# A change to a kernel

A Trainium2 kernel in Tile for eight cores. Each change is traced through the code before it is run; then its result is given, and at the end why.

## The inputs

From the reference program:

~~~python
D_MODEL = 2048
BATCH = 1
SEQ = 512
DEPTH = 1
P_DIM = 256
CONV_CH = 1024
CONV_WIDTH = 31
ATTN_HEADS = 8
ATTN_HEAD_DIM = 64
ATTN_V_DIM = 2 * ATTN_HEAD_DIM
Q_BLOCK = 128
N_BRANCHES = 2
PEER_HEADS = 8
PEER_N_KEYS = 128
PEER_N_EXPERTS = PEER_N_KEYS * PEER_N_KEYS
PEER_KEY_DIM = 256
PEER_HALF = PEER_KEY_DIM // 2
PEER_TOPK = 16
TOKEN_BLOCK = 128
LN_EPS = 1e-5
ALPHA = (2.0 * DEPTH) ** 0.25
BETA = (8.0 * DEPTH) ** -0.25
COL_CONV = 2 * CONV_CH
COL_Q = ATTN_HEADS * 2 * ATTN_HEAD_DIM
COL_K = ATTN_HEADS * 2 * ATTN_HEAD_DIM
COL_V = ATTN_HEADS * ATTN_V_DIM
COL_GATE = N_BRANCHES * D_MODEL
IN_COLS = COL_CONV + COL_Q + COL_K + COL_V + COL_GATE
SPLITS = (COL_CONV, COL_CONV + COL_Q, COL_CONV + COL_Q + COL_K, COL_CONV + COL_Q + COL_K + COL_V)
kernel_name = "hybrid_conv_diffattn_peer_deepnorm"
~~~

The reference program's inputs, by name, type and shape, before any split over the cores:

~~~text
x: bfloat16 [1, 512, 2048]
p: bfloat16 [1, 1, 512, 256]
w_in: bfloat16 [1, 2048, 9216]
b_gate: bfloat16 [1, 4096]
conv_dw_w: bfloat16 [1, 31, 1, 1024]
conv_dw_b: bfloat16 [1, 1024]
conv_ln_g: bfloat16 [1, 1024]
conv_ln_b: bfloat16 [1, 1024]
conv_w_out: bfloat16 [1, 1024, 2048]
attn_lambda_q1: bfloat16 [1, 64]
attn_lambda_k1: bfloat16 [1, 64]
attn_lambda_q2: bfloat16 [1, 64]
attn_lambda_k2: bfloat16 [1, 64]
attn_subln_g: bfloat16 [1, 128]
attn_w_o: bfloat16 [1, 1024, 2048]
w_out: bfloat16 [1, 2048, 2048]
ln1_g: bfloat16 [1, 2048]
ln1_b: bfloat16 [1, 2048]
peer_w_q: bfloat16 [1, 2048, 2048]
peer_sub_keys: bfloat16 [1, 8, 2, 128, 128]
peer_u: bfloat16 [1, 16384, 2048]
peer_v: bfloat16 [1, 16384, 2048]
ln2_g: bfloat16 [1, 2048]
ln2_b: bfloat16 [1, 2048]
ple_w_proj: bfloat16 [1, 256, 2048]
ple_w_gate: bfloat16 [1, 2048, 2048]
ple_b_gate: bfloat16 [1, 2048]
~~~

## The kernel

This version passes the check below. Parts that the changes do not touch are left out, as marked.

~~~python
import math
import concourse.bass as bass
import concourse.tile as tile
from concourse import mybir
BF = mybir.dt.bfloat16
F16 = mybir.dt.float16
F32 = mybir.dt.float32
U32 = mybir.dt.uint32
ACT = mybir.ActivationFunctionType
ALU = mybir.AluOpType
AXX = mybir.AxisListType.X
GROUPS = [list(range(8))]
ALL = ("core_a", "core_b", "hbm")
ALPHA = 2.0 ** 0.25
LAM_INIT = 0.8 - 0.6 * math.exp(0.0)
EPS = 1e-5
KB = 1024
ND = 3
def input_shard_spec():
    return {
# ... lines 21 to 32 left out
        "ple_w_proj": (None, None, ALL),
        "ple_w_gate": (None, None, ALL),
        "ple_b_gate": (None, ALL),
    }
def kernel(tc, ins, outs):
    with tc.sbuf_pool(name="big", bufs=1) as big, tc.sbuf_pool(name="sm", bufs=1) as sm, \
            tc.psum_pool(name="ps", bufs=1) as psp:
        with tc.manual_schedule(engines={mybir.EngineType.SP, mybir.EngineType.PE}):
# ... lines 41 to 47 stand in the diff
            inc = cc.remote_dma_broadcast_einops(out, in_, remote_sem=cc.sems[0], **pat)
            cc.wait_inc(cc.sems[0], inc, acquire=[out])
    O_UT, O_W, O_A, O_B, O_C, O_E, O_US = 0, 48 * KB, 112 * KB, 128 * KB, 144 * KB, 160 * KB, 176 * KB
    def bt(shape, dt, name, off):
        return big.tile(shape, dt, name=name, offset=off)
    def mm_ps(name="mm", shape=(128, 512), dt=F32):
        return psp.tile(list(shape), dt, name=name, tag="mm", bufs=4)
    def tr_ps(shape, dt, name="tr"):
        return psp.tile(list(shape), dt, name=name, tag="tr", bufs=2)
    def sm_ps(shape, dt, name="smp"):
        return psp.tile(list(shape), dt, name=name, tag="smp", bufs=2)
    def ts(out, in0, s1, op0, s2=None, op1=ALU.bypass):
        return V.tensor_scalar(out=out, in0=in0, scalar1=s1, scalar2=s2, op0=op0, op1=op1)
    idb = sm.tile([128, 128], BF, name="idb")
    G.memset(idb[:], 0.0)
    G.affine_select(out=idb[:], in_=idb[:], compare_op=ALU.not_equal, fill=1.0, base=0, pattern=[[-1, 128]], channel_multiplier=1)
    xn = bt([128, 4, 2048], BF, "xn", O_A)
    def load_x(b):
# ... lines 66 to 71 stand in the diff
    lamv = sm.tile([128, 4, 64], BF, name="lamv")
    def load_small():
        for j, nm in ((0, "conv_dw_b"), (1, "conv_ln_g"), (2, "conv_ln_b"), (3, "attn_subln_g")):
            SY.dma_start(out=vecs[:, j:j + 1], in_=ins[nm][0].rearrange("(p o) -> p o", o=1))
        for j, nm in enumerate(("attn_lambda_q1", "attn_lambda_k1", "attn_lambda_q2", "attn_lambda_k2")):
            SY.dma_start(out=lamv[:, j, :], in_=ins[nm][0:1, :].to_broadcast([128, 64]))
        for br in range(2):
            SY.dma_start(
                out=vecs[:, 8 + 2 * br:10 + 2 * br],
                in_=ins["b_gate"][0, bass.ds(pid * 256 + 2048 * br, 256)].rearrange("(m p) -> p m", p=128),
            )
        for j, nm in ((4, "ln1_g"), (6, "ln1_b"), (12, "ple_b_gate")):
            SY.dma_start(out=vecs[:, j:j + 2], in_=ins[nm][0].rearrange("(m p) -> p m", p=128))
    w_in = ins["w_in"][0].rearrange("(k p) c -> p k c", p=128)
    wsl = {}
    woff = {"q": 16, "k": 20, "v": 24, "a": 28, "g": 32}
    for nm, c0 in (("a", 0), ("g", 1024), ("q", 2048), ("k", 3072), ("v", 4096)):
        t = bt([128, 16, 128], BF, "w" + nm, O_W + woff[nm] * KB)
        SY.dma_start(out=t[:], in_=w_in[:, :, bass.ds(pid * 128 + c0, 128)])
        wsl[nm] = t
        if nm == "a":
            load_x(2)
            load_x(3)
        if nm == "k":
            load_small()
    wgt = []
    for br in range(2):
        t = bt([128, 16, 256], BF, f"wgt{br}", O_W + (36 + 8 * br) * KB)
        SY.dma_start(out=t[:], in_=w_in[:, :, bass.ds(pid * 256 + (5120 + 2048 * br), 256)])
        wgt.append(t)
    def slot(i):
        return i * 4 * KB if i < 12 else O_US + (i - 12) * 4 * KB
# ... lines 104 to 108 left out
        SY.dma_start(out=us[:], in_=ins["peer_u"][0, bass.ds(pid * 2048 + i * 128, 128), :])
        us_tiles.append(us)
    xc = bt([128, 4, 256], BF, "xc", O_C + 4 * KB)
    SY.dma_start(out=xc[:], in_=ins["x"][0, :, bass.ds(pid * 256, 256)].rearrange("(b p) c -> p b c", p=128))
    keys = sm.tile([128, 2, 128], BF, name="keys")
    SY.dma_start(out=keys[:], in_=ins["peer_sub_keys"][0, 0].rearrange("c n d -> n c d"))
# ... lines 115 to 117 left out
    wq = bt([128, 16, 256], BF, "wqp", O_E + 8 * KB)
    load_us(0)
    load_us(1)
    SY.dma_start(out=cwo[:], in_=ins["conv_w_out"][0].rearrange("(k p) c -> p k c", p=128))
    SY.dma_start(out=awo[:], in_=ins["attn_w_o"][0].rearrange("(k p) c -> p k c", p=128))
    load_us(2)
    SY.dma_start(out=wout[:], in_=ins["w_out"][0].rearrange("(k p) c -> p k c", p=128))
    load_us(3)
    SY.dma_start(out=wq[:], in_=ins["peer_w_q"][0].rearrange("(k p) c -> p k c", p=128))
    for i in range(4, 14):
        load_us(i)
    idh = sm.tile([128, 128], F16, name="idh")
# ... lines 130 to 162 left out
    xT = bt([128, 16, 512], BF, "xT", O_W)
    pa = mm_ps("pa")
    pg = mm_ps("pg")
    def xtr(b):
        for hf in range(2):
# ... lines 168 to 171 left out
            dst = xT[:, hf * 8:hf * 8 + 8, b * 128:(b + 1) * 128]
# ... lines 173 to 193 left out
    diag = bt([128, 31, 128], BF, "diag", O_B)
    for w in range(31):
        ts(diag[:, w, :], idb[:], dwf[:, w:w + 1], ALU.mult)
    def proj(w, c0=0):
        p = mm_ps("pj")
        for k in range(16):
            T.matmul(p[:], lhsT=w[:, k, c0:c0 + 128], rhs=xT[:, k, :], start=(k == 0), stop=(k == 15))
        return p
    def rsqrt(out, x, n, name):
        y = sm.tile([128, n], F32, name="rsy" + name)
        t = sm.tile([128, n], F32, name="rst" + name)
        ts(t[:].bitcast(U32), x.bitcast(U32), 1, ALU.logical_shift_right)
        ts(y[:].bitcast(U32), t[:].bitcast(U32), -1.0, ALU.mult, float(0x5F3759DF), ALU.add)
        for it in range(2):
            V.tensor_mul(t[:], y[:], y[:])
            V.scalar_tensor_tensor(out=t[:], in0=t[:], scalar=-0.5, in1=x, op0=ALU.mult, op1=ALU.mult)
            V.scalar_tensor_tensor(out=out if it == 1 else y[:], in0=t[:], scalar=1.5, in1=y[:], op0=ALU.add, op1=ALU.mult)
    vf = sm.tile([128, 24], F32, name="vf")
    ls = sm.tile([128, 4], F32, name="ls")
    lt = bt([128, 2, 64], F32, "lt", O_C + 14 * KB)
    V.tensor_copy(vf[:, 0:12], vecs[:, 0:12])
    ts(vf[:, 12:14], vf[:, 1:3], 0.5, ALU.mult)
    ts(vf[:, 14:18], vf[:, 8:12], 0.5, ALU.mult)
    ts(vf[:, 18:19], vf[:, 3:4], 1.0 - LAM_INIT, ALU.mult)
    V.tensor_mul(lt[:], lamv[:, 0:4:2, :], lamv[:, 1:4:2, :])
    V.tensor_reduce(out=ls[:, 0:2], in_=lt[:], axis=AXX, op=ALU.add)
    S.activation(out=ls[:, 0:2], in_=ls[:, 0:2], func=ACT.Exp)
    V.tensor_sub(ls[:, 2:3], ls[:, 1:2], ls[:, 0:1])
    ts(ls[:, 3:4], ls[:, 2:3], -LAM_INIT, ALU.add)
    tg = bt([128, 512], F32, "tg", O_B + 8 * KB)
    S.activation(out=tg[:], in_=pg[:], func=ACT.Tanh, scale=0.5)
    hp = bt([128, 544], F16, "hp", O_B + 10 * KB)
    V.memset(hp[:, 0:30], 0.0)
    V.scalar_tensor_tensor(out=hp[:, 30:542], in0=tg[:], scalar=1.0, in1=pa[:], op0=ALU.add, op1=ALU.mult)
# ... lines 228 to 245 stand in the diff
            T.matmul(p[:], lhsT=e2f[:, 0, :], rhs=v, start=(i == 0), stop=False)
            T.matmul(p[:], lhsT=e2b[:, 1, :], rhs=q, start=False, stop=(i == len(pairs) - 1))
        st = bt([2, n], F32, "st" + name, off)
        V.tensor_copy(st[:], p[:])
        sg = bt([16, n], F32, "sg" + name, off + n * 4)
        send(sg[:], st[:], repeat="R p f -> S (R p) f")
        return sg
    def stats_tok(sg, nb, n, eps, name):
        p = sm_ps([128, nb, 2], F32, "tk")
        for b in range(nb):
            T.matmul(p[:, b, :], lhsT=sg[:, b * 128:(b + 1) * 128], rhs=sel2[:], start=True, stop=True)
        mv = sm.tile([128, 2, nb], F32, name="mv" + name)
        ts(mv[:].rearrange("p k b -> p b k"), p[:], 1.0 / n, ALU.mult)
        mr = sm.tile([128, 2, nb], F16, name="mr" + name)
        V.tensor_copy(mr[:, 0, :], mv[:, 0, :])
        var = sm.tile([128, nb], F32, name="var" + name)
        V.tensor_mul(var[:], mv[:, 0, :], mv[:, 0, :])
        V.tensor_sub(var[:], mv[:, 1, :], var[:])
        ts(var[:], var[:], 0.0, ALU.max, eps, ALU.add)
        rsqrt(mr[:, 1, :], var[:], nb, name)
        return mr
# ... lines 267 to 276 stand in the diff
    fac = sm.tile([128, 8], F32, name="fac")
    es = {}
    def scores(b):
        L = (b + 1) * 128
        for m in range(2):
            s = mm_ps("sc")
            r0 = 64 * m
            T.matmul(s[:, 0:L], lhsT=qT[r0:r0 + 64, b * 128:(b + 1) * 128], rhs=kT[r0:r0 + 64, 0:L], start=True, stop=False)
            T.matmul(s[:, 0:L], lhsT=ones[:], rhs=alr[:, 0:L], start=False, stop=False)
            T.matmul(s[:, b * 128:L], lhsT=idb[:], rhs=msk[:], start=False, stop=True)
            V.tensor_reduce(out=nmx[:, b, m:m + 1], in_=s[:, 0:L], axis=AXX, op=ALU.max)
            ts(nmx[:, b, m:m + 1], nmx[:, b, m:m + 1], -0.125, ALU.mult)
            e = bt([128, 512], F16, f"e{b}{m}", O_C + 8 * KB + (2 * (b % 2) + m) * KB)
            S.activation(out=e[:, 0:L], in_=s[:, 0:L], func=ACT.Exp, scale=0.125, bias=nmx[:, b, m:m + 1], accum_out=zs[:, b, m:m + 1])
            es[b, m] = e
    aws = {}
    def combine(b):
        L = (b + 1) * 128
        rz = fac[:, 2 * b:2 * b + 1]
        V.reciprocal(rz, zs[:, b, 1:2])
        V.scalar_tensor_tensor(out=rz, in0=rz, scalar=zs[:, b, 0:1], in1=ls[:, 3:4], op0=ALU.mult, op1=ALU.mult)
        aw = bt([128, 512], F16, f"aw{b}", O_B + 10 * KB)
        V.scalar_tensor_tensor(out=aw[:, 0:L], in0=es[b, 1][:, 0:L], scalar=rz, in1=es[b, 0][:, 0:L], op0=ALU.mult, op1=ALU.add)
        p = tr_ps([128, 4, 128], F16)
        for kb in range(b + 1):
            T.transpose(p[:, kb, :], aw[:, kb * 128:(kb + 1) * 128], idh[:])
        aT = bt([128, 4, 128], F16, f"aT{b}", O_B + 11 * KB)
        V.tensor_copy(aT[:, 0:b + 1, :], p[:, 0:b + 1, :])
        aws[b] = aT
# ... lines 306 to 316 stand in the diff
    scores(1)
    vn = bt([128, 4, 128], F16, "vn", O_B + 15 * KB)
    p = tr_ps([128, 4, 128], F16)
# ... lines 320 to 354 stand in the diff
        for hf in range(2):
            p = tr_ps([128, 8, 128], BF)
            for kk in range(8):
                k = hf * 8 + kk
                T.transpose(p[:, kk, :], us_tiles[i][:, k * 128:(k + 1) * 128], idb[:])
            if hf == 0 and not act:
                V.tensor_copy(ut[:, 0:8, :], p[:])
# ... lines 362 to 367 stand in the diff
    for b in range(4):
        S.activation(out=osc[:, b * 128:(b + 1) * 128], in_=po[:, b * 128:(b + 1) * 128], func=ACT.Square, scale=r0t[:, b:b + 1], accum_out=oss[:, b:b + 1])
    ts(oss[:], oss[:], 1.0 / 128.0, ALU.mult, EPS, ALU.add)
    rs = sm.tile([128, 4], F32, name="rso")
    rsqrt(rs[:], oss[:], 4, "o")
# ... lines 373 to 378 stand in the diff
    S.activation(out=th[:], in_=c32[:], func=ACT.Tanh, scale=vf[:, 12:13], bias=vf[:, 13:14])
    ts(c32[:], c32[:], vf[:, 12:13], ALU.mult, vf[:, 13:14], ALU.add)
# ... lines 381 to 394 stand in the diff
        for nm, w, g in (("yc", cwo, gc), ("ya", awo, go)):
            p = mm_ps(nm, (128, 2, 256))
            for m in range(2):
                for k in range(8):
                    T.matmul(p[:, m, :], lhsT=w[:, k, m * 128:(m + 1) * 128], rhs=g[:, k, t0:t0 + 256], start=(k == 0), stop=(k == 7))
            ps.append(p)
        m0 = bt([128, 2, 256], F32, f"m0{h}", O_C + 8 * KB)
        V.scalar_tensor_tensor(out=m0[:], in0=gt[:, 0:2, t0:t0 + 256], scalar=1.0, in1=ps[0][:], op0=ALU.add, op1=ALU.mult)
        m1 = bt([128, 2, 256], F32, f"m1{h}", O_C + 10 * KB)
        V.scalar_tensor_tensor(out=m1[:], in0=gt[:, 2:4, t0:t0 + 256], scalar=1.0, in1=ps[1][:], op0=ALU.add, op1=ALU.mult)
        mx = bt([128, 2, 256], F16, f"mx{h}", O_C + (12 + h) * KB)
        V.tensor_add(mx[:], m0[:], m1[:])
        mg = bt([128, 8, 2, 256], F16, f"mg{h}", O_B + 8 * KB * h)
        send(mg[:].rearrange("p r m t -> p r (m t)"), mx[:].rearrange("p m t -> p (m t)"), repeat="R p f -> S p R f")
        return mg
    def zmm(h, mg, mid=None):
        t0 = 256 * h
        zps = mm_ps("z", (128, 2, 256))
        for m in range(2):
            if m and mid:
                mid()
            for k in range(16):
                T.matmul(zps[:, m, :], lhsT=wout[:, k, m * 128:(m + 1) * 128], rhs=mg[:, k // 2, k % 2, :], start=(k == 0), stop=(k == 15))
        z2 = bt([128, 2, 256], F32, f"z2{h}", O_W + (36 + 2 * h) * KB)
        V.scalar_tensor_tensor(out=z2[:], in0=xcT[:, :, t0:t0 + 256], scalar=2.0 * ALPHA, in1=zps[:], op0=ALU.mult, op1=ALU.add)
        z16 = bt([128, 2, 256], F16, f"z16{h}", O_W + (40 + h) * KB)
        V.tensor_copy(z16[:], z2[:])
# ... lines 422 to 428 stand in the diff
        stats_bc(bc[:, 1, :], mr, 1, 2)
        V.tensor_tensor(out=z2[:], in0=z2[:], in1=bc[:, 0:1, :].to_broadcast([128, 2, 256]), op=ALU.subtract)
# ... lines 431 to 438 stand in the diff
    utr(1)
    z2A, zpA = zmm(0, mgA)
    utr(2)
    sgA = []
    z2B, zpB = zmm(1, mgB, lambda: sgA.append(stats_send(zpA, 256, "z0", O_W + 60 * KB)))
# ... lines 444 to 452 stand in the diff
    utr(7, True)
    Wall = bt([128, 16, 512], F16, "Wall", O_B)
    qpT = bt([128, 2, 512], F16, "qpT", O_A + 8 * KB)
    sc = bt([128, 4, 2, 128], F32, "scr", O_A)
    def qp(h):
# ... lines 458 to 464 stand in the diff
            p = sm_ps([128, 2, 128], F32, "sps")
            for c in range(2):
# ... lines 467 to 522 stand in the diff
    Vt = {}
    def load_v(i):
        Vt[i] = bt([128, 2048], BF, f"v{i}", O_W + vslot[i] * 4 * KB)
        SY.dma_start(out=Vt[i][:], in_=ins["peer_v"][0, i * 128:(i + 1) * 128, :])
    for i in range(16):
        load_v(i)
        if i == 3:
# ... lines 530 to 532 left out
    ixu = sm.tile([128, 4, 2, 16], U32, name="ixu")
    def top16(vals, idx, src, tmp):
        V.max(out=vals[:, 0:8], in_=src)
        V.max_index(out=idx[:, 0:8], in_max=vals[:, 0:8], in_values=src)
        V.match_replace(out=tmp, in_to_replace=vals[:, 0:8], in_values=src, imm_value=-3.0e38)
        V.max(out=vals[:, 8:16], in_=tmp)
        V.max_index(out=idx[:, 8:16], in_max=vals[:, 8:16], in_values=tmp)
    for b in range(4):
        for c in range(2):
            tmp = sm.tile([128, 128], F32, name="tk", tag="tk", bufs=2)
            top16(val[:, b, c, :], ixu[:, b, c, :], sc[:, b, c, :], tmp[:])
    cand = bt([128, 4, 16, 16], F32, "cand", O_A + 4 * KB)
    for b in range(4):
        V.tensor_tensor(
            out=cand[:, b, :, :],
            in0=val[:, b, 0, :].unsqueeze(2).to_broadcast([128, 16, 16]),
            in1=val[:, b, 1, :].unsqueeze(1).to_broadcast([128, 16, 16]),
            op=ALU.add,
# ... lines 551 to 558 left out
    pab = sm.tile([128, 2, 64], U32, name="pab")
    V.tensor_scalar(out=pab[:, 0, :], in0=posu[:].rearrange("p b k -> p (b k)"), scalar1=4, scalar2=None, op0=ALU.logical_shift_right)
    V.tensor_scalar(out=pab[:, 1, :], in0=posu[:].rearrange("p b k -> p (b k)"), scalar1=15, scalar2=None, op0=ALU.bitwise_and)
# ... lines 562 to 564 left out
    for c in range(2):
        mk = bt([128, 64, 16], F16, f"mk{c}", O_A + 10 * KB)
        V.tensor_tensor(
            out=mk[:],
            in0=pabh[:, c, :].unsqueeze(2).to_broadcast([128, 64, 16]),
            in1=io16[:, 0:16].unsqueeze(1).to_broadcast([128, 64, 16]),
            op=ALU.is_equal,
        )
        V.tensor_tensor(
            out=mk[:].rearrange("p (b k) a -> p b k a", b=4),
            in0=mk[:].rearrange("p (b k) a -> p b k a", b=4),
            in1=ixh[:, :, c, :].unsqueeze(2).to_broadcast([128, 4, 16, 16]),
            op=ALU.mult,
        )
        with nc.allow_low_precision(reason="sum of one nonzero index below 128, exact in fp16"):
            V.tensor_reduce(out=Lt[:, :, c, :], in_=mk[:].rearrange("p (b k) a -> p b k a", b=4), axis=AXX, op=ALU.add)
    eb = sm.tile([128, 4, 16], F32, name="eb")
    V.tensor_tensor(out=eb[:], in0=best[:], in1=best[:, :, 0:1].to_broadcast([128, 4, 16]), op=ALU.subtract)
    S.activation(out=eb[:], in_=eb[:], func=ACT.Exp)
    gz = sm.tile([128, 4], F32, name="gz")
    V.tensor_reduce(out=gz[:], in_=eb[:], axis=AXX, op=ALU.add)
    V.reciprocal(gz[:], gz[:])
    V.tensor_tensor(out=Lt[:, :, 2, :], in0=eb[:], in1=gz[:].unsqueeze(2).to_broadcast([128, 4, 16]), op=ALU.mult)
# ... lines 588 to 599 stand in the diff
        pl = sm_ps([16, 2, 3, 128], F16, "pl")
        for bb in range(2):
# ... lines 602 to 610 stand in the diff
    V.tensor_copy(Lf[:], Lr[:])
    Lw = sm.tile([128, 4, 16], F32, name="Lw")
    Grs = [bt([128, 8, 16, 16], F16, f"Gr{q}", O_E + 4 * KB * q) for q in range(4)]
    Gss = [bt([128, 8, 16, 16], F16, f"Gs{q}", O_A + 4 * KB * q if q < 2 else slot(8 + q)) for q in range(4)]
    def gbuild(t4):
        q, r4 = t4 // 4, t4 % 4
        oj = sm.tile([128, 4, 128], F16, name="oj", tag="oj", bufs=2)
        oi = sm.tile([128, 4, 128], F16, name="oi", tag="oi", bufs=2)
        p = sm_ps([128, 4, 128], F32, "gps")
        for u in range(4):
            t = t4 * 4 + u
            wt = Lf[:, 2, t:t + 1] if q < ND else Lw[:, q, t - 16 * q:t - 16 * q + 1]
            V.tensor_scalar(out=oj[:, u, :], in0=io16[:], scalar1=Lf[:, 1, t:t + 1], scalar2=None, op0=ALU.is_equal)
            V.tensor_scalar(out=oi[:, u, :], in0=io16[:], scalar1=Lf[:, 0, t:t + 1], scalar2=wt, op0=ALU.is_equal, op1=ALU.mult)
            T.matmul(p[:, u, :], lhsT=oj[:, u, :], rhs=oi[:, u, :], start=True, stop=True)
        S.copy(Gss[q][:].rearrange("p s i t -> p (s i) t")[:, :, r4 * 4:r4 * 4 + 4], p[:].rearrange("p u i -> p i u"))
        if r4 == 3:
            send(Grs[q][:].rearrange("p r i t -> p r (i t)"), Gss[q][:].rearrange("p s i t -> p s (i t)"), rearrange="R p S f -> S p R f")
    def wmul(q, n=2):
        w = Wall[:, :, q * 128:(q + 1) * 128].rearrange("p i (r t) -> p i r t", r=8)
        g = Grs[q][:].rearrange("p r i t -> p i r t")
        for c in range(n):
            sl = slice(c * 16 // n, (c + 1) * 16 // n)
            if q < ND:
# ... lines 635 to 637 left out
            else:
                S.copy(w[:, sl], g[:, sl])
# ... lines 640 to 643 left out
    def swap16(dst, src, name, mul=None):
        tp = sm.tile([128, 32], F32, name="tp" + name, tag="tp", bufs=2)
        V.transpose(out=tp[:], in_=src[:].rearrange("p r b -> p (r b)"))
        t0 = sm.tile([128, 16], F32, name="sw" + name, tag="sw", bufs=2)
        ts(t0[:], tp[:, 0:16], mk2[:, 0:1], ALU.mult)
        V.scalar_tensor_tensor(out=dst if mul is None else t0[:], in0=tp[:, 16:32], scalar=mk2[:, 1:2], in1=t0[:], op0=ALU.mult, op1=ALU.add)
# ... lines 650 to 655 left out
        V.scalar_tensor_tensor(out=i2[:], in0=li, scalar=128.0, in1=lj, op0=ALU.mult, op1=ALU.add)
# ... lines 657 to 665 left out
    def dot(n):
# ... lines 667 to 670 left out
        if k % 4 == 3:
            V.scalar_tensor_tensor(out=pr, in0=ug[:], scalar=1.0, in1=x1reps[q][:], op0=ALU.mult, op1=ALU.mult, accum_out=acc)
        else:
            V.tensor_tensor(out=pr, in0=ug[:], in1=x1reps[q][:], op=ALU.mult)
            S.activation(out=pr, in_=pr, func=ACT.Identity, accum_out=acc)
    def dots_end(q):
        h2 = sm.tile([128, 2, 16], F32, name=f"h2{q}", tag="i2", bufs=2)
        for c in range(2):
            S.activation(out=h2[:, c, :], in_=hgs[q][:], func=ACT.Gelu_apprx_tanh)
        swap16(Lw[:, q, :], h2, f"h{q}", Lf[:, 2, q * 16:q * 16 + 16])
    gidx(ND)
# ... lines 682 to 685 left out
    def hook(k):
# ... lines 687 to 690 left out
        if n == 57:
            for d in range(8):
                dot(d)
                gather(d + 8)
        if n >= 112 and n % 8 == 0:
            gbuild(n // 8 - 6)
    us_order = [11, 12, 13]
# ... lines 698 to 704 stand in the diff
        dot(d)
# ... lines 706 to 814 stand in the diff
        for m in range(2):
            T.transpose(po2[:, m * 128:(m + 1) * 128], ocs[b][:, m, :], idh[:])
        ob = sm.tile([128, 256], BF, name="ob", tag="ob", bufs=1)
# ... lines 818 to 831 stand in the diff
    gbuild(12)
    gbuild(13)
    ymm(1, 1)
    ln2_sum(0)
    gbuild(14)
    gbuild(15)
    ymm(1, 2)
# ... lines 839 to 856 left out
~~~

## The check

Each version is built for the chip and then run in the instruction-level simulator with its race detector on. The run must end, and the outputs must be finite and agree with the reference within bounds. A version can fail by a data race, a semaphore race, a deadlock, NaN or inf, wrong values, a read of memory that it has not written, or a refusal by the build. The simulator fills memory that was never written with NaN and refuses most reads of bytes that still belong to an earlier tile. Tile gives a tile its slot at its first write; tiles of one tag take their slots in the order in which the code first writes them, while other ready work may be reordered; a deadlock over slots is found when the kernel is built.

## Change 1, to the kernel above

~~~diff
--- before.py
+++ after.py
@@ -41,7 +41,6 @@
             _emit(tc, ins, outs, big, sm, psp)
 def _emit(tc, ins, outs, big, sm, psp):
     nc = tc.nc
-    pid = nc.partition_id()
     V, S, G, T, SY = nc.vector, nc.scalar, nc.gpsimd, nc.tensor, nc.sync
     def send(out, in_, **pat):
         with tc.collective(replica_groups=GROUPS, shared_outs=[out], sems=1) as cc:
@@ -66,6 +65,7 @@
         SY.dma_start(out=xn[:, b, :], in_=ins["x"][0, b * 128:(b + 1) * 128, :])
     load_x(0)
     load_x(1)
+    pid = nc.partition_id()
     dwr = sm.tile([31, 128], BF, name="dwr")
     S.dma_start(out=dwr[:], in_=ins["conv_dw_w"][0, :, 0, :])
     vecs = sm.tile([128, 14], BF, name="vecs")
@@ -228,18 +228,6 @@
     pq = proj(wsl["q"])
     qT = bt([128, 512], F16, "qT", O_B + 12 * KB)
     S.copy(qT[:], pq[:])
-    pc = mm_ps("pc")
-    for w in range(31):
-        T.matmul(pc[:], lhsT=diag[:, w, :], rhs=hp[:, w:w + 512], start=(w == 0), stop=(w == 30))
-    c32 = bt([128, 512], F32, "c32", O_B + 8 * KB)
-    S.activation(out=c32[:], in_=pc[:], func=ACT.Identity, bias=vf[:, 0:1])
-    c16 = bt([128, 512], F16, "c16", O_B + 4 * KB)
-    V.tensor_copy(c16[:], c32[:])
-    csq = bt([128, 512], BF, "csq", O_B + 5 * KB)
-    S.activation(out=csq[:], in_=c32[:], func=ACT.Square)
-    pk = proj(wsl["k"])
-    kT = bt([128, 512], F16, "kT", O_B + 13 * KB)
-    S.copy(kT[:], pk[:])
     def stats_send(pairs, n, name, off):
         p = sm_ps([2, n], F32, "st")
         for i, (v, q) in enumerate(pairs):
@@ -267,10 +255,43 @@
     def stats_bc(dst, mr, kind, nb):
         for b in range(nb):
             T.matmul(dst[:, b * 128:(b + 1) * 128], lhsT=mr[:, kind, b:b + 1].to_broadcast([128, 128]), rhs=idh[:], start=True, stop=True)
-    csg = stats_send([(c16[:], csq[:])], 512, "c", O_W + 60 * KB)
+    pk = proj(wsl["k"])
+    kT = bt([128, 512], F16, "kT", O_B + 13 * KB)
+    S.copy(kT[:], pk[:])
     pv = proj(wsl["v"])
     vT = bt([128, 512], F16, "vT", O_B + 14 * KB)
     S.copy(vT[:], pv[:])
+    fillq = []
+    def fill(n):
+        for _ in range(min(n, len(fillq))):
+            fillq.pop(0)()
+    conv = {}
+    def conv_step(w):
+        if w == 0:
+            conv["p"] = sm_ps([128, 512], F32, "pc")
+        T.matmul(conv["p"][:], lhsT=diag[:, w, :], rhs=hp[:, w:w + 512], start=(w == 0), stop=(w == 30))
+        if w == 30:
+            c32 = bt([128, 512], F32, "c32", O_B + 8 * KB)
+            S.activation(out=c32[:], in_=conv["p"][:], func=ACT.Identity, bias=vf[:, 0:1])
+            c16 = bt([128, 512], F16, "c16", O_B + 4 * KB)
+            V.tensor_copy(c16[:], c32[:])
+            csq = bt([128, 512], BF, "csq", O_B + 5 * KB)
+            S.activation(out=csq[:], in_=c32[:], func=ACT.Square)
+            conv["c"] = (c32, c16, csq)
+    for w in range(31):
+        fillq.append(lambda w=w: conv_step(w))
+    gt = bt([128, 4, 512], F16, "gt", O_C)
+    gps = {}
+    def gate_step(j, k):
+        br, m = j // 2, j % 2
+        if k == 0:
+            gps[j] = mm_ps("pj")
+        T.matmul(gps[j][:], lhsT=wgt[br][:, k, m * 128:(m + 1) * 128], rhs=xT[:, k, :], start=(k == 0), stop=(k == 15))
+        if k == 15:
+            S.activation(out=gt[:, j, :], in_=gps[j][:], func=ACT.Tanh, scale=0.5, bias=vf[:, 14 + j:15 + j])
+    for j in range(4):
+        for k in range(16):
+            fillq.append(lambda j=j, k=k: gate_step(j, k))
     zs = sm.tile([128, 4, 2], F32, name="zs")
     nmx = sm.tile([128, 4, 2], F32, name="nmx")
     oss = sm.tile([128, 4], F32, name="oss")
@@ -306,11 +327,6 @@
     def attend(b):
         for kb in range(b + 1):
             T.matmul(po[:, b * 128:(b + 1) * 128], lhsT=aws[b][:, kb, :], rhs=vn[:, kb, :], start=(kb == 0), stop=(kb == b))
-    gt = bt([128, 4, 512], F16, "gt", O_C)
-    def gate(j):
-        br, m = j // 2, j % 2
-        p = proj(wgt[br], m * 128)
-        S.activation(out=gt[:, j, :], in_=p[:], func=ACT.Tanh, scale=0.5, bias=vf[:, 14 + j:15 + j])
     go = bt([128, 8, 512], F16, "go", O_A + 8 * KB)
     gc = bt([128, 8, 512], F16, "gc", O_A)
     scores(0)
@@ -320,35 +336,6 @@
     for b in range(4):
         T.transpose(p[:, b, :], vT[:, b * 128:(b + 1) * 128], idh[:])
     V.tensor_copy(vn[:], p[:])
-    gate(0)
-    cmu = mm_ps("cmu")
-    crs = mm_ps("crs")
-    po = sm_ps([128, 512], F32, "po")
-    combine(0)
-    scores(2)
-    combine(1)
-    attend(0)
-    attend(1)
-    scores(3)
-    gate(1)
-    cmr = stats_tok(csg, 4, 1024.0, EPS, "c")
-    combine(2)
-    xcT = bt([128, 2, 512], BF, "xcT", O_W + 16 * KB)
-    p = tr_ps([128, 2, 512], BF)
-    for m in range(2):
-        for b in range(4):
-            T.transpose(p[:, m, b * 128:(b + 1) * 128], xc[:, b, m * 128:(m + 1) * 128], idb[:])
-    nc.any.tensor_copy(xcT[:], p[:])
-    attend(2)
-    combine(3)
-    keyT = sm.tile([128, 2, 128], BF, name="keyT")
-    p = tr_ps([128, 2, 128], BF)
-    for c in range(2):
-        T.transpose(p[:, c, :], keys[:, c, :], idb[:])
-    nc.any.tensor_copy(keyT[:], p[:])
-    attend(3)
-    stats_bc(cmu, cmr, 0, 4)
-    stats_bc(crs, cmr, 1, 4)
     uts = {}
     def utr(i, act=False):
         ut = bt([128, 16, 128], BF, f"ut{i}", slot(ut_slot[i]))
@@ -362,6 +349,24 @@
             else:
                 S.copy(ut[:, hf * 8:hf * 8 + 8, :], p[:])
         uts[i] = ut
+    fill(10)
+    po = sm_ps([128, 512], F32, "po")
+    combine(0)
+    scores(2)
+    fill(11)
+    combine(1)
+    attend(0)
+    scores(3)
+    fill(10)
+    combine(2)
+    attend(1)
+    fill(6)
+    c32, c16, csq = conv["c"]
+    csg = stats_send([(c16[:], csq[:])], 512, "c", O_W + 60 * KB)
+    combine(3)
+    attend(2)
+    fill(10)
+    attend(3)
     osc = bt([128, 512], F32, "osc", O_B)
     r0t = sm.tile([128, 4], F32, name="r0t")
     V.reciprocal(r0t[:], zs[:, :, 0])
@@ -373,6 +378,25 @@
     V.tensor_mul(rs[:], rs[:], r0t[:])
     on = bt([128, 4, 128], F16, "on", O_B + 2 * KB)
     V.tensor_tensor(out=on[:], in0=po[:].rearrange("p (b v) -> p b v", b=4), in1=rs[:].unsqueeze(2).to_broadcast([128, 4, 128]), op=ALU.mult)
+    fill(8)
+    cmr = stats_tok(csg, 4, 1024.0, EPS, "c")
+    xcT = bt([128, 2, 512], BF, "xcT", O_W + 16 * KB)
+    p = tr_ps([128, 2, 512], BF)
+    for m in range(2):
+        for b in range(4):
+            T.transpose(p[:, m, b * 128:(b + 1) * 128], xc[:, b, m * 128:(m + 1) * 128], idb[:])
+    nc.any.tensor_copy(xcT[:], p[:])
+    fill(6)
+    p = tr_ps([128, 4, 128], F16)
+    for b in range(4):
+        T.transpose(p[:, b, :], on[:, b, :], idh[:])
+    oT = bt([128, 512], F16, "oT", O_B + 3 * KB)
+    ts(oT[:], p[:].rearrange("p b v -> p (b v)"), vf[:, 18:19], ALU.mult)
+    send(go[:], oT[:], repeat="R p f -> S p R f")
+    cmu = mm_ps("cmu")
+    crs = mm_ps("crs")
+    stats_bc(cmu, cmr, 0, 4)
+    stats_bc(crs, cmr, 1, 4)
     V.tensor_sub(c32[:], c32[:], cmu[:])
     V.tensor_mul(c32[:], c32[:], crs[:])
     th = bt([128, 512], F32, "th", O_B + 6 * KB)
@@ -381,14 +405,12 @@
     cn = bt([128, 512], F16, "cn", O_C + 14 * KB)
     V.scalar_tensor_tensor(out=cn[:], in0=th[:], scalar=1.0, in1=c32[:], op0=ALU.add, op1=ALU.mult)
     send(gc[:], cn[:], repeat="R p f -> S p R f")
-    gate(2)
-    p = tr_ps([128, 4, 128], F16)
-    for b in range(4):
-        T.transpose(p[:, b, :], on[:, b, :], idh[:])
-    oT = bt([128, 512], F16, "oT", O_B + 3 * KB)
-    ts(oT[:], p[:].rearrange("p b v -> p (b v)"), vf[:, 18:19], ALU.mult)
-    send(go[:], oT[:], repeat="R p f -> S p R f")
-    gate(3)
+    keyT = sm.tile([128, 2, 128], BF, name="keyT")
+    p = tr_ps([128, 2, 128], BF)
+    for c in range(2):
+        T.transpose(p[:, c, :], keys[:, c, :], idb[:])
+    nc.any.tensor_copy(keyT[:], p[:])
+    fill(64)
     def branches(h):
         t0 = 256 * h
         ps = []
@@ -422,7 +444,7 @@
         zq = bt([128, 2, 256], BF, f"zq{h}", O_W + (42 + h) * KB)
         S.activation(out=zq[:], in_=z2[:], func=ACT.Square)
         return z2, [(z16[:, m, :], zq[:, m, :]) for m in range(2)]
-    x1T = bt([128, 2, 16, 256], F16, "x1T", O_C)
+    x1T = bt([128, 16, 512], F16, "x1T", O_C)
     def norm1(h, z2, mr):
         bc = mm_ps("bc", (128, 2, 256))
         stats_bc(bc[:, 0, :], mr, 0, 2)
@@ -431,8 +453,26 @@
         V.tensor_tensor(out=z2[:], in0=z2[:], in1=bc[:, 1:2, :].to_broadcast([128, 2, 256]), op=ALU.mult)
         x1c = bt([128, 2, 256], F16, f"x1c{h}", O_W + (44 + h) * KB)
         for m in range(2):
-            ts(x1c[:, m, :].rearrange("p (q r t) -> p r q t", q=4, r=4), z2[:, m, :].rearrange("p (r q t) -> p r q t", q=4, r=4), vf[:, 4 + m:5 + m], ALU.mult, vf[:, 6 + m:7 + m], ALU.add)
-        send(x1T[:, h].rearrange("p (r m) t -> p r (m t)", r=8), x1c[:].rearrange("p m t -> p (m t)"), repeat="R p f -> S p R f")
+            ts(x1c[:, m, :], z2[:, m, :], vf[:, 4 + m:5 + m], ALU.mult, vf[:, 6 + m:7 + m], ALU.add)
+        send(x1T[:, :, 256 * h:256 * h + 256].rearrange("p (r m) t -> p r m t", r=8), x1c[:], repeat="R p m t -> S p R m t")
+    pw = bt([128, 2, 256], BF, "pw", O_A + 2 * KB)
+    SY.dma_start(out=pw[:], in_=ins["ple_w_proj"][0].rearrange("(k p) c -> p k c", p=128))
+    pn = bt([128, 4, 256], BF, "pn", O_A)
+    SY.dma_start(out=pn[:], in_=ins["p"][0, 0].rearrange("(b p) c -> p b c", p=128))
+    pnT = bt([128, 2, 4, 128], BF, "pnT", O_A + 3 * KB)
+    eT = bt([128, 2, 512], F16, "eT", O_A + 14 * KB)
+    def ple_t():
+        p = tr_ps([128, 2, 4, 128], BF)
+        for k in range(2):
+            for b in range(4):
+                T.transpose(p[:, k, b, :], pn[:, b, k * 128:(k + 1) * 128], idb[:])
+        S.copy(pnT[:], p[:])
+    def ple_e():
+        for m in range(2):
+            p = sm_ps([128, 512], F32, "e")
+            for k in range(2):
+                T.matmul(p[:], lhsT=pw[:, k, m * 128:(m + 1) * 128], rhs=pnT[:, k].rearrange("p b t -> p (b t)"), start=(k == 0), stop=(k == 1))
+            S.mul(eT[:, m, :], p[:], 0.5)
     utr(0)
     mgA = branches(0)
     mgB = branches(1)
@@ -444,9 +484,11 @@
     mrA = stats_tok(sgA[0], 2, 2048.0, 4.0 * EPS, "z0")
     utr(3, True)
     sgB = stats_send(zpB, 256, "z1", O_W + 62 * KB)
+    ple_t()
     utr(4, True)
     norm1(0, z2A, mrA)
     mrB = stats_tok(sgB, 2, 2048.0, 4.0 * EPS, "z1")
+    ple_e()
     utr(5, True)
     norm1(1, z2B, mrB)
     utr(6, True)
@@ -458,7 +500,7 @@
         p = mm_ps("qp", (128, 2, 256))
         for c in range(2):
             for k in range(16):
-                T.matmul(p[:, c, :], lhsT=wq[:, k, c * 128:(c + 1) * 128], rhs=x1T[:, h, k, :], start=(k == 0), stop=(k == 15))
+                T.matmul(p[:, c, :], lhsT=wq[:, k, c * 128:(c + 1) * 128], rhs=x1T[:, k, 256 * h:256 * h + 256], start=(k == 0), stop=(k == 15))
         S.copy(qpT[:, :, 256 * h:256 * h + 256], p[:])
     def qs(h):
         for b in (2 * h, 2 * h + 1):
@@ -467,56 +509,49 @@
                 T.matmul(p[:, c, :], lhsT=qpT[:, c, b * 128:(b + 1) * 128], rhs=keyT[:, c, :], start=True, stop=True)
             S.copy(sc[:, b, :, :], p[:])
     hps = {}
-    NC = 64 * ND
-    def hmm(i, h=None, hook=None):
+    NC = 128 * ND
+    def hmm(i, c0=0, c1=NC, hook=None):
         if i not in hps:
-            hps[i] = mm_ps("h", (128, 2, NC))
-        p = hps[i]
+            hps[i] = mm_ps("h")
         for k in range(16):
-            if h is None:
-                T.matmul(p[:], lhsT=uts[i][:, k, :], rhs=x1T[:, :, k, 0:NC], start=(k == 0), stop=(k == 15))
-            else:
-                T.matmul(p[:, h, :], lhsT=uts[i][:, k, :], rhs=x1T[:, h, k, 0:NC], start=(k == 0), stop=(k == 15))
+            T.matmul(hps[i][:, c0:c1], lhsT=uts[i][:, k, :], rhs=x1T[:, k, c0:c1], start=(k == 0), stop=(k == 15))
             if hook:
                 hook(k)
     def hact(i):
-        S.activation(
-            out=Wall[:, i, 0:2 * NC].rearrange("p (q h x) -> p h q x", q=ND, h=2),
-            in_=hps[i][:].rearrange("p h (q x) -> p h q x", q=ND),
-            func=ACT.Gelu_apprx_tanh,
-        )
-    x1os = []
-    def own_x1(b):
-        x1s = bt([128, 2, 2, 16, 4], F16, f"x1s{b}", O_A + 14 * KB)
-        src = x1T[:, bass.ds(pid // 4, 1), :, bass.ds((pid % 4) * 16 + b * 64, 16)].rearrange("p h (sh s m) t -> p (h sh) m s t", sh=2, m=2)
-        for sh in range(2):
-            for m in range(2):
-                S.copy(x1s[:, m, sh].rearrange("p t s -> p s t"), src[:, sh, m, :, :])
+        S.activation(out=Wall[:, i, 0:NC], in_=hps[i][:, 0:NC], func=ACT.Gelu_apprx_tanh)
+    x1ss, x1os = {}, {}
+    def own(q):
+        return x1T[:, :, bass.ds(pid * 16 + q * 128, 16)]
+    def own_cp(b):
+        x1ss[b] = bt([128, 2, 4, 16, 2], F16, f"x1s{b}", O_A + 12 * KB + 512 * b)
+        for m in range(2):
+            S.copy(x1ss[b][:, m].rearrange("p n t s -> p n s t"), own(b).rearrange("p (n s m) t -> p m n s t", n=4, s=2)[:, m])
+    def own_tr(b):
         p = tr_ps([128, 2, 128], F16)
         for m in range(2):
-            T.transpose(p[:, m, :], x1s[:, m].rearrange("p sh t s -> p (sh t s)"), idh[:])
-        x1o = sm.tile([128, 256], F16, name="x1o", tag="x1o", bufs=4)
-        S.copy(x1o[:], p[:].rearrange("p m c -> p (m c)"))
-        x1os.append(x1o)
-    x1reps = {}
-    def own_rep(q):
-        xd = bt([128, 16, 8, 16], F16, f"xd{q}", O_E)
-        own = x1T[:, bass.ds(pid // 4, 1), :, bass.ds((pid % 4) * 16 + q * 64, 16)].rearrange("p h k t -> p (h k) t")
-        S.copy(xd[:], own.unsqueeze(2).to_broadcast([128, 16, 8, 16]))
+            T.transpose(p[:, m, :], x1ss[b][:, m].rearrange("p n t s -> p (n t s)"), idh[:])
+        x1os[b] = sm.tile([128, 256], F16, name="x1o", tag="x1o", bufs=4)
+        S.copy(x1os[b][:], p[:].rearrange("p m c -> p (m c)"))
+    xds, x1reps = {}, {}
+    def rep_cp(q):
+        xds[q] = bt([128, 16, 8, 16], F16, f"xd{q}", O_E + 4 * KB * (q - 2))
+        S.copy(xds[q][:], own(q).unsqueeze(2).to_broadcast([128, 16, 8, 16]))
+    def rep_tr(q):
         xr = bt([128, 2048], F16, f"xr{q}", O_E + 4 * KB * q)
         for hf in range(2):
             p = tr_ps([128, 8, 128], F16)
             for kk in range(8):
-                T.transpose(p[:, kk, :], xd[:, hf * 8 + kk].rearrange("p r t -> p (r t)"), idh[:])
+                T.transpose(p[:, kk, :], xds[q][:, hf * 8 + kk].rearrange("p r t -> p (r t)"), idh[:])
             S.copy(xr[:, hf * 1024:hf * 1024 + 1024], p[:].rearrange("p k c -> p (k c)"))
         x1reps[q] = xr
     qp(0)
-    hmm(0, 0)
+    hmm(0, 0, 256)
     qs(0)
     qp(1)
-    hmm(0, 1)
+    hmm(0, 256, NC)
     qs(1)
     hact(0)
+    rep_cp(3)
     hmm(1)
     hact(1)
     vslot = [11] + list(range(11)) + [12, 13, 14, 15]
@@ -588,12 +623,18 @@
     for i, u in ((2, 8), (3, 9), (4, 10), (5, 14)):
         utr(u, True)
         if i == 3:
-            own_rep(3)
+            rep_tr(3)
+        if i == 4:
+            own_tr(0)
+            own_tr(1)
+        if i == 5:
+            own_tr(2)
+            own_tr(3)
         hmm(i)
         hact(i)
-        if i >= 4:
-            own_x1(2 * i - 8)
-            own_x1(2 * i - 7)
+        if i == 3:
+            for b in range(4):
+                own_cp(b)
     utr(15, True)
     Ls = bt([16, 8, 3, 64], F16, "Ls", O_A + 8 * KB)
     for half in range(2):
@@ -602,9 +643,8 @@
             for kd in range(3):
                 T.transpose(pl[:, bb, kd, :], Lt[:, half * 2 + bb, kd, :], idh[:])
         for bb in range(2):
-            for q2 in range(2):
-                t0 = bb * 32 + q2 * 16
-                V.tensor_copy(Ls[:, 4 * half:4 * half + 4, :, t0:t0 + 16], pl[:, bb, :, q2 * 64:q2 * 64 + 64].rearrange("p k (r t) -> p r k t", r=4))
+            t0 = 32 * half + 16 * bb
+            V.tensor_copy(Ls[:, :, :, t0:t0 + 16], pl[:, bb].rearrange("p k (s t) -> p s k t", s=8))
     Lr = sm.tile([128, 3, 64], F16, name="Lr")
     send(Lr[:].rearrange("p k t -> p (k t)"), Ls[:].rearrange("p s k t -> p s (k t)"), rearrange="R p S f -> S (R p) f")
     Lf = sm.tile([128, 3, 64], F32, name="Lf")
@@ -698,7 +738,7 @@
     for i in range(6, 16):
         if us_order:
             utr(us_order.pop(0), True)
-        hmm(i, None, hook)
+        hmm(i, hook=hook)
         hact(i)
     wmul(0, 4)
     for d in range(8, 16):
@@ -706,109 +746,85 @@
     dots_end(3)
     pgw = bt([128, 16, 256], BF, "pgw", O_A)
     SY.dma_start(out=pgw[:], in_=ins["ple_w_gate"][0].rearrange("(k p) c -> p k c", p=128))
-    pw = bt([128, 2, 256], BF, "pw", O_A + 8 * KB)
-    SY.dma_start(out=pw[:], in_=ins["ple_w_proj"][0].rearrange("(k p) c -> p k c", p=128))
-    pn = bt([128, 4, 256], BF, "pn", O_A + 9 * KB)
-    SY.dma_start(out=pn[:], in_=ins["p"][0, 0].rearrange("(b p) c -> p b c", p=128))
-    pnT = bt([128, 2, 4, 128], BF, "pnT", O_A + 11 * KB)
-    lgs = bt([128, 256], BF, "lgs", O_A + 13 * KB)
-    lbs = bt([128, 256], BF, "lbs", O_A + 13 * KB + 512)
+    lgs = bt([128, 256], BF, "lgs", O_A + 11 * KB)
+    lbs = bt([128, 256], BF, "lbs", O_A + 11 * KB + 512)
     for t, nm in ((lgs, "ln2_g"), (lbs, "ln2_b")):
-        for sh in range(2):
+        for n in range(4):
             SY.dma_start(
-                out=t[sh * 64:(sh + 1) * 64, :],
-                in_=ins[nm][0, sh * 1024:(sh + 1) * 1024].rearrange("(o s f) -> o s f", o=1, s=4).to_broadcast([16, 4, 256]),
+                out=t[n * 32:(n + 1) * 32, :],
+                in_=ins[nm][0, n * 512:(n + 1) * 512].rearrange("(o s f) -> o s f", o=1, s=2).to_broadcast([16, 2, 256]),
             )
     pbg = sm.tile([128, 2], F32, name="pbg")
     ts(pbg[:], vecs[:, 12:14], 0.5, ALU.mult)
-    tki = bt([128, 129], U32, "tki", O_A + 14 * KB)
+    tki = bt([128, 129], U32, "tki", O_A + 8 * KB)
     G.iota(tki[:, 0:128], pattern=[[1, 128]], base=0, channel_multiplier=0)
     G.iota(tki[:, 128:129], pattern=[[0, 1]], base=0, channel_multiplier=1)
-    ts(tki[:], tki[:], 2, ALU.logical_shift_right, 15, ALU.bitwise_and)
-    tkf = bt([128, 129], F32, "tkf", O_A + 15 * KB)
+    ts(tki[:], tki[:], 1, ALU.logical_shift_right, 15, ALU.bitwise_and)
+    tkf = bt([128, 129], F32, "tkf", O_A + 9 * KB)
     V.tensor_copy(tkf[:], tki[:])
     b8 = sm.tile([128, 128], F32, name="b8")
-    ts(b8[:], tkf[:, 0:128], tkf[:, 128:129], ALU.is_equal, 1.0 / 8.0, ALU.mult)
-    eT = bt([128, 2, 512], F16, "eT", O_US + 8 * KB)
-    def ple_t():
-        p = tr_ps([128, 2, 4, 128], BF)
-        for k in range(2):
-            for b in range(4):
-                T.transpose(p[:, k, b, :], pn[:, b, k * 128:(k + 1) * 128], idb[:])
-        S.copy(pnT[:], p[:])
-    def ple_e():
-        for m in range(2):
-            p = sm_ps([128, 512], F32, "e")
-            for k in range(2):
-                T.matmul(p[:], lhsT=pw[:, k, m * 128:(m + 1) * 128], rhs=pnT[:, k].rearrange("p b t -> p (b t)"), start=(k == 0), stop=(k == 1))
-            S.mul(eT[:, m, :], p[:], 0.5)
-    ov = outs[0][0].rearrange("(r q t) d -> q r t d", r=8, q=4)
+    ts(b8[:], tkf[:, 0:128], tkf[:, 128:129], ALU.is_equal, 1.0 / 2048.0, ALU.mult)
+    ov = outs[0][0].rearrange("(q t) d -> q t d", q=4)
     Ys, yss = {}, {}
     def ymm(b, n):
         if n == 0:
             Ys[b] = bt([128, 2048], F16, f"Y{b}", O_US + (b % 2) * 4 * KB)
-            yss[b] = bt([128, 256], F16, f"ys{b}", O_A + 14 * KB + 512 * (1 + b % 2))
+            yss[b] = bt([128, 256], F16, f"ys{b}", O_A + 12 * KB + 512 * (b % 2))
         Y, ys = Ys[b], yss[b]
         p = mm_ps("y")
         for i in range(16):
             T.matmul(p[:], lhsT=Wall[:, i, b * 128:(b + 1) * 128], rhs=Vt[i][:, n * 512:(n + 1) * 512], start=(i == 0), stop=(i == 15))
         S.copy(Y[:, n * 512:n * 512 + 512], p[:])
-        if n % 2 == 1:
-            sh = n // 2
-            dst, src = ys[sh * 64:(sh + 1) * 64, :], Y[:, sh * 1024:(sh + 1) * 1024]
-            with tc.collective(replica_groups=GROUPS, shared_outs=[dst], shared_ins=[src], sems=1) as cc:
-                inc = cc.remote_dma_broadcast_einops(dst, src, remote_sem=cc.sems[0], reduce="R (S t) (s f) -> S (t s) f", sizes={"S": 8, "s": 4}, op=ALU.add)
-                cc.wait_inc(cc.sems[0], inc, acquire=[dst], acquire_for_writing=[src])
+        dst, src = ys[n * 32:(n + 1) * 32, :], Y[:, n * 512:(n + 1) * 512]
+        with tc.collective(replica_groups=GROUPS, shared_outs=[dst], shared_ins=[src], sems=1) as cc:
+            inc = cc.remote_dma_broadcast_einops(dst, src, remote_sem=cc.sems[0], reduce="R (S t) (s f) -> S (t s) f", sizes={"S": 8, "s": 2}, op=ALU.add)
+            cc.wait_inc(cc.sems[0], inc, acquire=[dst], acquire_for_writing=[src])
     zfs, bas, x2gs, ocs = {}, {}, {}, {}
     def ln2_sum(b):
-        z = bt([128, 256], F32, f"zf{b}", O_US + 10 * KB)
-        V.scalar_tensor_tensor(out=z[:], in0=x1os[b][:], scalar=ALPHA, in1=yss[b][:], op0=ALU.mult, op1=ALU.add)
-        bs = sm.tile([128, 6], F32, name="bs", tag="bs", bufs=1)
-        V.bn_stats(out=bs[:], in_=z[:])
-        ba = sm.tile([128, 4], F32, name="ba", tag="ba", bufs=1)
-        V.bn_aggr(out=ba[:, 0:2], in_=bs[:])
-        V.tensor_mul(ba[:, 2:3], ba[:, 0:1], ba[:, 0:1])
-        V.tensor_add(ba[:, 1:2], ba[:, 1:2], ba[:, 2:3])
+        z = bt([128, 256], F32, f"zf{b}", slot(3) + (b % 2) * KB)
+        ba = sm.tile([128, 2], F32, name="ba", tag="ba", bufs=2)
+        V.scalar_tensor_tensor(out=z[:], in0=x1os[b][:], scalar=ALPHA, in1=yss[b][:], op0=ALU.mult, op1=ALU.add, accum_out=ba[:, 0:1])
+        zs2 = bt([128, 256], F32, f"zs2{b}", slot(4) + (b % 2) * KB)
+        S.activation(out=zs2[:], in_=z[:], func=ACT.Square, accum_out=ba[:, 1:2])
         p = sm_ps([128, 2], F32, "b8p")
-        T.matmul(p[:], lhsT=b8[:], rhs=ba[:, 0:2], start=True, stop=True)
-        mv = sm.tile([128, 4], F32, name="mv2", tag="mv2", bufs=1)
+        T.matmul(p[:], lhsT=b8[:], rhs=ba[:], start=True, stop=True)
+        mv = sm.tile([128, 4], F32, name="mv2", tag="mv2", bufs=2)
         V.tensor_copy(mv[:, 0:2], p[:])
-        V.tensor_mul(mv[:, 2:3], mv[:, 0:1], mv[:, 0:1])
-        V.tensor_sub(mv[:, 2:3], mv[:, 1:2], mv[:, 2:3])
+        V.scalar_tensor_tensor(out=mv[:, 2:3], in0=mv[:, 0:1], scalar=mv[:, 0:1], in1=mv[:, 1:2], op0=ALU.mult, op1=ALU.subtract, reverse1=True)
         ts(mv[:, 2:3], mv[:, 2:3], 0.0, ALU.max, EPS, ALU.add)
         rsqrt(mv[:, 3:4], mv[:, 2:3], 1, f"t{b}")
-        ts(z[:], z[:], mv[:, 0:1], ALU.subtract, mv[:, 3:4], ALU.mult)
-        V.tensor_mul(z[:], z[:], lgs[:])
-        x2 = sm.tile([128, 256], F16, name="x2", tag="x2", bufs=1)
-        V.tensor_add(x2[:], z[:], lbs[:])
+        zh = bt([128, 256], F16, f"zh{b}", slot(5) + (b % 2) * KB)
+        ts(zh[:], z[:], mv[:, 0:1], ALU.subtract, mv[:, 3:4], ALU.mult)
+        V.tensor_mul(zh[:], zh[:], lgs[:])
+        x2 = bt([128, 256], F16, f"x2{b}", slot(5) + (b % 2) * KB + 512)
+        V.tensor_add(x2[:], zh[:], lbs[:])
         zfs[b] = x2
     def x2_send(b):
         p = tr_ps([128, 2, 128], F16)
         for m in range(2):
             T.transpose(p[:, m, :], zfs[b][:, m * 128:(m + 1) * 128], idh[:])
-        x2l = sm.tile([128, 2, 4, 2, 16], F16, name="x2l", tag="x2l", bufs=1)
-        for m in range(2):
-            V.tensor_copy(x2l[:, :, :, m, :].rearrange("p sh s t -> p sh t s"), p[:, m].rearrange("p (sh t s) -> p sh t s", sh=2, s=4))
+        x2l = bt([128, 4, 2, 2, 16], F16, f"x2l{b}", slot(6) + (b % 2) * KB)
+        for m in range(2):
+            V.tensor_copy(x2l[:, :, :, m, :].rearrange("p n s t -> p n t s"), p[:, m].rearrange("p (n t s) -> p n t s", n=4, s=2))
         x2g = bt([128, 8, 16, 16], F16, f"x2g{b}", O_E + (b % 2) * 4 * KB)
-        send(x2g[:].rearrange("p r k t -> p r (k t)"), x2l[:].rearrange("p sh s m t -> p (sh s m t)"), repeat="R p f -> S p R f")
+        send(x2g[:].rearrange("p r k t -> p r (k t)"), x2l[:].rearrange("p n s m t -> p (n s m t)"), repeat="R p f -> S p R f")
         x2gs[b] = x2g
     def gate2(b):
         x2g = x2gs[b]
-        p = mm_ps("pl2", (128, 2, 128))
-        for m in range(2):
+        oc = bt([128, 2, 128], F16, f"oc{b}", slot(6) + (b % 2) * KB + 512)
+        for m in range(2):
+            p = mm_ps("pl2", (128, 128))
             for k in range(16):
-                T.matmul(p[:, m, :], lhsT=pgw[:, k, m * 128:(m + 1) * 128], rhs=x2g[:, :, k, :], start=(k == 0), stop=(k == 15))
-        tt = bt([128, 2, 128], F32, f"tt{b}", O_US + 11 * KB)
-        oc = sm.tile([128, 2, 128], F16, name="oc", tag="oc", bufs=1)
-        for m in range(2):
-            S.activation(out=tt[:, m, :], in_=p[:, m, :], func=ACT.Tanh, scale=0.5, bias=pbg[:, m:m + 1])
-            V.scalar_tensor_tensor(out=tt[:, m, :].rearrange("p (r t) -> p r t", r=8), in0=tt[:, m, :].rearrange("p (r t) -> p r t", r=8), scalar=1.0, in1=eT[:, m, :].rearrange("p (r q t) -> p q r t", r=8, q=4)[:, b], op0=ALU.add, op1=ALU.mult)
-        V.tensor_tensor(
-            out=oc[:].rearrange("p m (r t) -> p r m t", r=8),
-            in0=tt[:].rearrange("p m (r t) -> p r m t", r=8),
-            in1=x2g[:, :, bass.ds(pid * 2, 2), :],
-            op=ALU.add,
-        )
+                T.matmul(p[:], lhsT=pgw[:, k, m * 128:(m + 1) * 128], rhs=x2g[:, :, k, :], start=(k == 0), stop=(k == 15))
+            tt = bt([128, 128], F32, f"tt{b}{m}", slot(7) + (b % 2) * KB + 512 * m)
+            S.activation(out=tt[:], in_=p[:], func=ACT.Tanh, scale=0.5, bias=pbg[:, m:m + 1])
+            V.scalar_tensor_tensor(out=tt[:], in0=tt[:], scalar=1.0, in1=eT[:, m, b * 128:(b + 1) * 128], op0=ALU.add, op1=ALU.mult)
+            V.tensor_tensor(
+                out=oc[:, m].rearrange("p (r t) -> p r t", r=8),
+                in0=tt[:].rearrange("p (r t) -> p r t", r=8),
+                in1=x2g[:, :, bass.ds(pid * 2 + m, 1), :].rearrange("p r o t -> p (r o) t"),
+                op=ALU.add,
+            )
         ocs[b] = oc
     def out_send(b):
         po2 = sm_ps([128, 256], F16, "po2")
@@ -818,14 +834,11 @@
         S.copy(ob[:], po2[:])
         og = bt([128, 8, 256], BF, f"og{b}", slot((9, 8)[b % 2]))
         send(og[:], ob[:], repeat="R p f -> S p R f")
-        for r in range(8):
-            (SY, S)[r % 2].dma_start(out=ov[b, r], in_=og[r * 16:r * 16 + 16].rearrange("t s f -> t (s f)"))
+        SY.dma_start(out=ov[b], in_=og[:].rearrange("p r f -> p (r f)"))
     ymm(0, 0)
     wmul(1)
     ymm(0, 1)
-    ple_t()
     ymm(0, 2)
-    ple_e()
     wmul(2)
     ymm(0, 3)
     ymm(1, 0)
~~~

### Trace

1. Inventory, in diff order.
- `pid = nc.partition_id()` moves below `load_x(1)`.
- The block of 31 conv matmuls with `c32`, `c16`, `csq` is removed; `pk`/`kT` move below `stats_bc`.
- New `fillq` of closures: 31 `conv_step` (PSUM tag `smp`, reading `diag` and `hp`), then 64 `gate_step` (tag `mm`, writing `gt`).
- `gate(j)` is removed. The attention sequence is re-interleaved with `fill(n)`; `cmu`, `crs`, `xcT`, `keyT` and the `go` send move later.
- `x1T` becomes `[128, 16, 512]`; its send becomes 4-D.
- `pw`, `pn`, `pnT`, `eT` move up; `eT` goes into O_A.
- `hmm`, `hact` and `own_*` use token order with NC = 384; `rep_cp`/`rep_tr` and `own_cp`/`own_tr` are split.
- `Ls` is reindexed; `lgs`, `lbs`, `tki`, `b8`, `ymm`, `ln2_sum` and `x2_send` go to 32-partition quarters; `gate2` and the output DMA change too.

2. Does anything read `pid` before its new place? `load_x` uses only `b`; `send` does not name it. The first printed users, `load_small` and the weight loads, follow the new line. Closed.

3. Fill counts. `fillq` holds closures 0..30 for conv and 31..94 for the gates. The calls run `fill(10)`, `fill(11)`, `fill(10)`, `fill(6)`, `fill(10)`, `fill(8)`, `fill(6)`, `fill(64)`. After the third, 31 are gone, so conv is complete, and `c32, c16, csq = conv["c"]` after `fill(6)` finds its key. The gates take 6+10+8+6 = 30, then the remaining 34. Counts and names close.

4. PSUM tags. `smp` has two buffers: `pc` takes one at conv step 0, `po` the other, and `st` takes `pc`'s after the Identity activation of step 30. `tk` can take `st`'s after `V.tensor_copy(st[:], p[:])`. At `cmu` and `crs`, the only open `mm` accumulator from the gates is j = 1, at step 14, so three of four are used. No shortage.

5. SBUF for conv outputs. `diag` spans O_B+0..7936 bytes. `c16` at O_B+4 KiB and `csq` at O_B+5 KiB overlap it, but are written only after step 30, when its last reader has been issued. `c32` at O_B+8 KiB takes the bytes of `tg`, last read when `hp` is made. These close.

6. What else stands on bytes that conv still reads? `hp = bt([128, 544], F16, "hp", O_B + 10 * KB)` spans 544·2 = 1088 bytes: O_B+10240..11328. In `combine`, `aw = bt([128, 512], F16, f"aw{b}", O_B + 10 * KB)` covers O_B+10240..11264, wholly inside `hp`; `aT` at O_B+11 KiB overlaps its last 64 bytes. Formerly all 31 conv matmuls stood before any `combine`, so `hp` was finished first. Now it depends on the fills.

7. Run by hand:
- `fill(10)`: conv steps 0..9 read `hp[:, w:w + 512]`.
- `combine(0)`: V writes `aw0`; T transposes `aw0`.
- `scores(2)`, then `fill(11)`: conv steps 10..20.
- `combine(1)`: `aw1`.
- `attend(0)`, `scores(3)`, then `fill(10)`: conv steps 21..30, the last reads of `hp`.
So the first write of `aw0` needs a slot that `hp` holds until step 30, while steps 10..30 are written later.

8. Could PE run steps 10..30 ahead of the transpose of `aw0`? The body stands under `tc.manual_schedule(engines={mybir.EngineType.SP, mybir.EngineType.PE})`, which by its name and by the hand interleaving keeps PE in code order. `T.transpose(p[:, kb, :], aw[:, ...], idh[:])` then precedes conv step 10 on PE. The cycle: step 10 stands behind the transpose; the transpose needs V's write of `aw0`; that write needs the release of `hp`; that needs steps 10..30. Is a fill hidden between? The definitions of `scores` and `combine` are printed and hold none, and the lines between the two `scores` calls and `fill(10)` hold none. Nothing breaks the loop.

9. Might `aw0` simply overwrite `hp`? Tile gives a slot at first write, and the release depends on all accessors, so the write waits instead; the result is a blocked schedule.

10. The same shape elsewhere: `pw` at O_A+2 KiB is loaded in code before `branches` reads `gc` at O_A+0..8 KiB. The SP load waits for `gc`. Its readers are the PE matmuls of `branches(0)` and `branches(1)`; these need `gc`, `go` and the weights `cwo`/`awo`, loaded earlier on SP. No printed line makes them wait on this load, though the queue used by the collective is not printed. No cycle is shown.

11. Token order. `own(q)` takes tokens q·128+pid·16..+16. `Ls` takes column s·16+t of block `half*2+bb` into t0 = 32·half+16·bb, which is 16 times the block: 0, 16, 32, 48. `wmul` splits each 128 tokens by `r=8`. They agree.

12. Final norm. Partition n·32+t·2+s shifted right by 1 and masked by 15 gives t; eight partitions of 256 values make 2048, matching 1/2048. With `reverse1`, the variance is E[z²] − mean². `x1s` is 512 bytes per block at O_A+12 KiB and ends at 14 KiB, where `eT` starts. Closed.

13. Forecast: the cycle over the slot of `hp` is met first and does not depend on timing, since PE order is fixed by the code. The build should find the deadlock. The remaining doubt is whether PE really keeps code order.

Verdict before the run: it deadlocks (chance of passing: 6 in 100).

### Result

The version deadlocked.

~~~text
concourse.bass_interp.DeadlockException: Deadlock detected!
Tile aw0_616 (needed by I-617, InstTensorScalarPtr from kernel.py::320) is waiting for a slot of tag 'offset=141312 bytes=1024 bufs=1 align_bytes=32' of pool 'big' (bufs=1); live tiles on the bytes of that tag's free slots: hp_496.
If tiles on the same bytes must be live at the same time, give one of them other bytes, for example with offset= or a larger ring window.
Core 0, ins I-619, InstMatmult from kernel.py::323 deadlocked waiting for instruction I-617, InstTensorScalarPtr from kernel.py::320 to complete in instruction I-619
Core 0, ins I-621, InstTensorCopy from kernel.py::325 deadlocked waiting for instruction I-619, InstMatmult from kernel.py::323 to complete in instruction I-621
Core 0, ins I-623, InstMatmult from kernel.py::305 deadlocked waiting for instruction I-619, InstMatmult from kernel.py::323 to start in instruction I-623
Core 0, ins I-624, InstMatmult from kernel.py::306 deadlocked waiting for instruction I-623, InstMatmult from kernel.py::305 to start in instruction I-624
Core 0, ins I-625, InstMatmult from kernel.py::307 deadlocked waiting for instruction I-624, InstMatmult from kernel.py::306 to start in instruction I-625
Core 0, ins I-626, InstTensorReduce from kernel.py::308 deadlocked waiting for instruction I-624, InstMatmult from kernel.py::306 to complete in instruction I-626
Core 0, ins I-626, InstTensorReduce from kernel.py::308 deadlocked waiting for instruction I-625, InstMatmult from kernel.py::307 to complete in instruction I-626
Core 0, ins I-627, InstTensorScalarPtr from kernel.py::59 deadlocked waiting for instruction I-626, InstTensorReduce from kernel.py::308 to complete in instruction I-627
Core 0, ins I-629, InstActivation from kernel.py::311 deadlocked waiting for instruction I-626, InstTensorReduce from kernel.py::308 to complete in instruction I-629
Core 0, ins I-629, InstActivation from kernel.py::311 deadlocked waiting for instruction I-625, 
~~~

## Trying a fix

Steps 6 to 8 found this fault. Offset 141312 is `O_B + 10 * KB`: `aw0_616` waits there for `hp_496`, and PE stands behind I-619. A repair must separate `hp` from `aw` and `aT`; exchanging the places of `hp` and `tg` keeps the interleaving.

~~~diff
--- before.py
+++ after.py
@@ -221,7 +221,7 @@
     V.tensor_sub(ls[:, 2:3], ls[:, 1:2], ls[:, 0:1])
     ts(ls[:, 3:4], ls[:, 2:3], -LAM_INIT, ALU.add)
-    tg = bt([128, 512], F32, "tg", O_B + 8 * KB)
+    tg = bt([128, 512], F32, "tg", O_B + 10 * KB)
     S.activation(out=tg[:], in_=pg[:], func=ACT.Tanh, scale=0.5)
-    hp = bt([128, 544], F16, "hp", O_B + 10 * KB)
+    hp = bt([128, 544], F16, "hp", O_B + 8 * KB)
     V.memset(hp[:, 0:30], 0.0)
     V.scalar_tensor_tensor(out=hp[:, 30:542], in0=tg[:], scalar=1.0, in1=pa[:], op0=ALU.add, op1=ALU.mult)
~~~

`tg` fills 10 to 12 KiB of O_B and dies when `hp` is made, before `aw0` and `aT0`. `hp` takes 1088 bytes from 8 KiB, past `diag`; only `c32` follows there, written after conv step 30. `qT` starts at 12 KiB. The new risks are a left-out tile near 11 KiB and a later fault that the first deadlock hid, such as the `pw` load waiting for `gc`. Both look smaller than the cure. Chance of passing: 82 in 100.

The patched version passed the check.

The run confirms that with `hp` and `tg` exchanged the slots close; the patched version was not run on a chip. The patch cures the fault and gives up no part of the change. "only `c32` follows there" is false: `mg1` and `Wall` later cover those bytes too. "must separate" holds only while the interleaving stays: by the code, filling all of conv before `combine(0)` would also break this cycle, at the cost of that overlap.

## Why change 1 failed

The rule, from the message and from Tile's order of first writes: a tile cannot take bytes on which another tile is live, so its first write waits for that tile's last use. Before the change, all 31 conv matmuls stood ahead of any `combine`, and that order alone let the wait of `aw0` for `hp` end. After it, conv steps 10 to 30 stand on PE behind the transpose of `aw0`, whose write waits for them.

By the code, `aT` had to leave the bytes of `hp` too: `attend(0)` needs `aT0` and stands before steps 21 to 30.

On a chip. The build stops while the instructions are being ordered, so no program exists and nothing reaches a chip.

The trace in hindsight. Steps 6 to 8 decided it, and they hold: the overlap of the two tiles, the fills that finish conv only after `combine(0)` and `combine(1)`, and PE held in code order.

Step 8 took that order from the name `manual_schedule` and the hand interleaving, and step 13 left it as a doubt. The message supports it, with I-623 waiting for I-619 "to start". Step 9's reading, that the write waits rather than overwrites, is confirmed by the wait of `aw0_616`.

Step 6 noted the 64-byte overlap of `aT`, but steps 7 to 9 did not follow it to its own cycle through `attend(0)`. The exchange takes both tiles off `hp`, so no run tested that cycle alone.

Step 1 is false on one move: the `go` send does not move later. It stood after the `gc` send and now stands before it. The deadlock does not turn on this.

Step 10 left the `pw` load open because the collective's queue is not printed. The patched version keeps that load and passes, so no deadlock comes from it there.

To carry over. When matmuls are spread out as filler between other work, list every tile placed by offset on the bytes of their operands and first written after those operands. Check that its first write neither is nor feeds an instruction standing ahead of the operand's last read on an engine held in code order.
